# A change to a kernel

A Trainium2 kernel in Tile for eight cores. Each change is traced through the code before it is run; then its result is given, and at the end why.

## The inputs

From the reference program:

~~~python
D_MODEL = 1024
BATCH = 1
SEQ = 512
DEPTH = 2
CHUNK = 64
EPS = 1e-6
NEG_INF = -1e30
ATTN_HEADS = 8
ATTN_KV_HEADS = 2
ATTN_GROUP = ATTN_HEADS // ATTN_KV_HEADS
ATTN_HEAD_DIM = 64
ATTN_WIDTH = ATTN_HEADS * ATTN_HEAD_DIM
ATTN_KV_WIDTH = ATTN_KV_HEADS * ATTN_HEAD_DIM
WINDOW = 128
WINDOW_CHUNKS = WINDOW // CHUNK
BAND = WINDOW_CHUNKS * CHUNK
NUM_BUCKETS = 32
MAX_DISTANCE = 128
POOL_WIDTH = D_MODEL // 2
POOL_WINDOWS = (2, 4, 8, 16)
POOL_GROUPS = len(POOL_WINDOWS)
POOL_GROUP_DIM = POOL_WIDTH // POOL_GROUPS
SSM_WIDTH = D_MODEL
SSM_HEAD_DIM = 64
SSM_HEADS = SSM_WIDTH // SSM_HEAD_DIM
SSM_GROUPS = 4
SSM_HEADS_PER_GROUP = SSM_HEADS // SSM_GROUPS
SSM_STATE = 128
SSM_CONV = 4
SSM_CHUNK = CHUNK
SSM_CONV_DIM = SSM_WIDTH + 2 * SSM_GROUPS * SSM_STATE
N_BRANCHES = 3
IN_WIDTH = sum(IN_SPLITS)
kernel_name = "hybrid_gated_streaming_block"
_drawn_inputs = setup_float32
def setup_float32(seed: int = 0) -> dict:
    key = jax.random.key(0)
    ks = jax.random.split(key, 24)
    f32 = jnp.float32
    def nrm(k, shape, sc):
        return jax.random.normal(k, shape, f32) * sc
    dt0 = jnp.exp(jax.random.uniform(ks[12], (DEPTH, SSM_HEADS), f32, float(np.log(1e-3)), float(np.log(1e-1))))
    return {
        'x': nrm(ks[0], (BATCH, SEQ, D_MODEL), 1.0),
        'c': nrm(ks[1], (BATCH, D_MODEL), 1.0),
        'w_ada': nrm(ks[2], (DEPTH, D_MODEL, 3 * D_MODEL), 0.5 * D_MODEL ** -0.5),
        'b_ada': nrm(ks[3], (DEPTH, 3 * D_MODEL), 0.02),
        'norm_w': 1.0 + nrm(ks[4], (DEPTH, D_MODEL), 0.02),
        'w_in': nrm(ks[5], (DEPTH, D_MODEL, IN_WIDTH), D_MODEL ** -0.5),
        'rel_bias': nrm(ks[6], (NUM_BUCKETS, ATTN_HEADS), 0.5),
        'attn_sinks': nrm(ks[7], (DEPTH, ATTN_HEADS), 1.0),
        'pool_w': nrm(ks[8], (DEPTH, POOL_GROUPS, POOL_GROUP_DIM, POOL_GROUP_DIM), POOL_GROUP_DIM ** -0.5),
        'pool_scale': 1.0 + nrm(ks[9], (DEPTH, POOL_WIDTH), 0.1),
        'conv_w': nrm(ks[10], (DEPTH, SSM_CONV, SSM_CONV_DIM), SSM_CONV ** -0.5),
        'conv_b': nrm(ks[11], (DEPTH, SSM_CONV_DIM), 0.02),
        'dt_bias': dt0 + jnp.log(-jnp.expm1(-dt0)),
        'a_log': jnp.log(jax.random.uniform(ks[13], (DEPTH, SSM_HEADS), f32, 1.0, 16.0)),
        'd_skip': 1.0 + nrm(ks[14], (DEPTH, SSM_HEADS), 0.1),
        'ssm_norm_w': 1.0 + nrm(ks[15], (DEPTH, SSM_WIDTH), 0.02),
        'w_pa': nrm(ks[16], (DEPTH, ATTN_WIDTH, D_MODEL), ATTN_WIDTH ** -0.5),
        'w_pb': nrm(ks[17], (DEPTH, POOL_WIDTH, D_MODEL), POOL_WIDTH ** -0.5),
        'w_pc': nrm(ks[18], (DEPTH, SSM_WIDTH, D_MODEL), SSM_WIDTH ** -0.5),
        'w_out': nrm(ks[19], (DEPTH, D_MODEL, D_MODEL), D_MODEL ** -0.5),
        'final_norm_w': 1.0 + nrm(ks[20], (D_MODEL,), 0.02),
    }
def setup_float32(seed=0):
    import zlib
    import numpy as np
    out = dict(_drawn_inputs(seed))
    spreads = {}
    factors = {'norm_w': 6.944,
     'rel_bias': 4.758,
     'attn_sinks': 8.0,
     'pool_scale': 4.02,
     'conv_b': 64.0,
     'd_skip': 200.0,
     'ssm_norm_w': 192.149,
     'final_norm_w': 27.304,
     'a_log': 2.864}
    for name, (base, spread) in spreads.items():
        noise = np.random.default_rng([zlib.crc32(name.encode()), seed]).standard_normal(out[name].shape)
        drawn = base * np.exp(spread * noise) if base else spread * noise
        out[name] = __import__('jax').numpy.asarray(drawn.astype(out[name].dtype))
    for name, factor in factors.items():
        out[name] = (out[name] * factor).astype(out[name].dtype)
    return out
def setup_inputs():
    return {k: jnp.asarray(v).astype(jnp.bfloat16) for k, v in setup_float32(0).items()}
~~~

## The kernel

This version passes the check below. Parts that the changes do not touch are left out, as marked.

~~~python
import numpy as np
import ml_dtypes
from concourse import bass, mybir
AF = mybir.ActivationFunctionType
OP = mybir.AluOpType
AX = mybir.AxisListType
BF = mybir.dt.bfloat16
F32 = mybir.dt.float32
EIGHT = ("core_a", "core_b", "hbm")
ALL = [list(range(8))]
EPS = 1e-6
def input_shard_spec():
    return {
# ... lines 14 to 16 left out
        "rel_bias": (None, EIGHT),
        "attn_sinks": (None, EIGHT),
        "dt_bias": (None, EIGHT),
        "a_log": (None, EIGHT),
        "d_skip": (None, EIGHT),
    }
def _consts():
    i = np.arange(128)
    ident = np.eye(128)
    tri = (i[:, None] <= i[None, :]).astype(np.float64)
    upper = (i[:, None] > i[None, :]).astype(np.float64)
    neg = np.where(i[:, None] > i[None, :], -1e30, 0.0)
    ones = np.ones((128, 128))
    return np.concatenate([ident, tri, upper, neg, ones], axis=1).astype(ml_dtypes.bfloat16)
def _pool_tables():
# ... lines 32 to 34 left out
    for g, w in enumerate((2, 4, 8, 16)):
# ... lines 36 to 48 left out
    b = ret + np.where(n < max_exact, n, large)
    return (np.arange(32)[:, None] == b[None, :]).astype(ml_dtypes.bfloat16)
def kernel(tc, ins, outs):
    nc = tc.nc
    from contextlib import ExitStack
    ET = mybir.EngineType
    with ExitStack() as st:
        sb = st.enter_context(tc.sbuf_pool(name="sb", bufs=1))
        wk = st.enter_context(tc.sbuf_pool(name="wk", bufs=1))
        pp = st.enter_context(tc.psum_pool(name="pp", bufs=1))
        st.enter_context(tc.manual_schedule(engines={ET.PE, ET.Activation, ET.DVE, ET.Pool, ET.SP}))
        _body(tc, nc, ins, outs, sb, wk, pp)
# ... lines 61 to 66 stand in the diff
    def bc3(ap, n, t=64):
        return ap.unsqueeze(2).to_broadcast([ap.shape[0], n, t])
    c_d = nc.inline_tensor(_consts(), name="k_consts")
    pool_d = nc.inline_tensor(_pool_tables(), name="k_pool")
    oh_d = nc.inline_tensor(_bucket_onehot(), name="k_onehot")
    f_d = nc.dram_tensor("k_fscratch", [64, 256], BF)
    ccol = sb.tile([128, 8], BF, name="ccol")
    bcol = sb.tile([128, 2, 3], BF, name="bcol")
    x_rows = sb.tile([64, 1024], BF, name="x_rows")
# ... lines 76 to 81 stand in the diff
    rb = sb.tile([32, 1], BF, name="rb")
    def row_bcast(t, off, n, npart):
        return bass.AP(tensor=t, offset=off, ap=[[0, npart], [1, n]])
    def ada_src(l, h):
# ... lines 86 to 109 stand in the diff
    ones = cst[:, 512:640]
    w_in = ins["w_in"]
    W = []
    pieces = []
    def piece(dst, src):
        pieces.append((dst, src))
    for l in range(2):
        wv = w_in[l].rearrange("(k p) c -> p k c", p=128)
        w = {}
        for nm, n in (("A", 258), ("x", 128), ("BC", 256), ("z", 128), ("gg", 128), ("gl", 384)):
            w[nm] = sb.tile([128, 8, n], BF, name=f"w{nm}{l}")
        w["pool"] = sb.tile([128, 8, 128], BF, name=f"wpool{l}")
        for nm in ("ab", "c", "o"):
            w[nm] = sb.tile([128, 8, 1024], BF, name=f"w{nm}", tag=f"w{nm}")
        W.append(w)
        piece(w["A"][:, :, 192:256], wv[:, :, bass.ds(1280 + pid * 64, 64)])
        piece(w["A"][:, :, 64:192], (wv, 512 + pid4 * 64, 128, 64))
        piece(w["A"][:, :, 256:258], wv[:, :, bass.ds(5376 + pid * 2, 2)])
        piece(w["A"][:, :, 0:64], wv[:, :, bass.ds(pid * 64, 64)])
        piece(w["x"][:], wv[:, :, bass.ds(3328 + pid * 128, 128)])
        piece(w["BC"][:, :, 0:128], wv[:, :, bass.ds(4352 + pid2 * 128, 128)])
        piece(w["BC"][:, :, 128:256], wv[:, :, bass.ds(4864 + pid2 * 128, 128)])
        piece(w["gg"][:], (wv, 768 + pid * 64, 1024, 64))
        piece(w["z"][:], wv[:, :, bass.ds(2304 + pid * 128, 128)])
        for h in range(2):
            piece(w["gl"][:, 4 * h:4 * h + 4], wv[:, 4 * h:4 * h + 4, bass.ds(5392 + pid * 384, 384)])
        piece(w["pool"][64:128], ins["pool_w"][l].rearrange("g (h c) d -> c (g h) d", h=2))
        for p0, nm in ((64, "w_pb"), (0, "w_pa")):
# ... lines 138 to 151 stand in the diff
            if fed[0] >= len(pieces):
                return
            dst, src = pieces[fed[0]]
            fed[0] += 1
            if isinstance(src, tuple):
                wv, off, step, n_ = src
                src = wv[:, :, bass.ds(off, step + n_)].rearrange("p k c -> p k c")
                a = src[:, :, 0:n_]
                b = src[:, :, step:step + n_]
                half = dst.shape[2] // 2
                for d_, s_ in ((dst[:, :, 0:half], a), (dst[:, :, half:], b)):
                    i = nc.sync.dma_start(out=d_, in_=s_)
                    if after is not None:
                        tc.add_manual_dep(i.ins, after.ins.name, SYNC, reason="meter")
                continue
# ... lines 167 to 178 stand in the diff
    r_y = [sb.tile([128, 8, 64], BF, name=f"r_y{l}") for l in range(2)]
    r_g = [sb.tile([128, 8, 192], BF, name=f"r_g{l}") for l in range(2)]
    r_o = sb.tile([128, 8, 512], BF, name="r_o")
    shared = [t[:] for t in r_mod + r_h[0] + r_h[1] + r_ab + r_y + r_g + [r_o]]
    with tc.collective(replica_groups=ALL, shared_outs=shared, sems=13) as cc:
        sem_i = [0]
        def exch(dst, src, **kw):
            sem = cc.sems[sem_i[0]]
            sem_i[0] += 1
            r = cc.remote_dma_broadcast_einops(dst, src, remote_sem=sem, **kw)
            cc.wait_inc(sem, 16, acquire=[dst])
        def gather(dst, src):
            f = "f" if len(src.shape) == 2 else "f g"
            exch(dst, src, repeat=f"R p {f} -> S p R {f}")
        def alltoall(dst, src):
            exch(dst, src, rearrange="R P S F -> S P R F")
        def ps(shape, tag, dt=F32):
            return pp.tile(shape, dt, name=tag, tag=tag, bufs={"mm": 3, "sm": 3, "tp": 2}[tag])
        def mm512():
            return ps([128, 512], "mm")
        def sm512():
            return ps([128, 512], "sm")
        def warm(n):
# ... lines 202 to 207 stand in the diff
        cact = sb.tile([128, 8, 2], BF, name="cact")
        V.tensor_copy(cact[:, :, 0], cf[:])
        V.tensor_tensor(out=cact[:, :, 1], in0=cf[:], in1=cact[:, :, 0], op=OP.subtract)
        mods = {}
        pcol = sb.tile([128, 128], F32, name="pcol")
        def modulation(l):
            mp = ps([128, 3, 2], "tp")
            for j in range(3):
                for k in range(8):
                    T.matmul(mp[:, j, :], lhsT=ada[l][:, k, 128 * j:128 * j + 128], rhs=cact[:, k, :],
                             start=(k == 0), stop=(k == 7))
            ms = wk.tile([128, 3], F32, name=f"ms{l}")
            V.tensor_tensor(out=ms[:], in0=mp[:, :, 0], in1=bcol[:, l, :], op=OP.add)
            i = V.tensor_tensor(out=ms[:], in0=mp[:, :, 1], in1=ms[:], op=OP.add)
            gather(r_mod[l][:], ms[:])
            return i
        def mod_finish(l):
            mt = r_mod[l][:].rearrange("p r j -> p (r j)")
            A = sb.tile([128, 8], F32, name=f"A{l}")
            V.scalar_tensor_tensor(out=A[:], in0=mt[:, 8:16], scalar=1.0, in1=pcol[:, 14 + 8 * l:22 + 8 * l],
                                   op0=OP.add, op1=OP.mult)
            gt = sb.tile([128, 8], F32, name=f"gt{l}")
# ... lines 230 to 240 stand in the diff
                for i, k in enumerate(idx[g]):
                    T.matmul(rp[:, g, :], lhsT=ones, rhs=sq[:, k, :], start=(i == 0), stop=(i == len(idx[g]) - 1))
            return rp
        def rstd_fin(rp, n, cnt):
            lt = wk.tile([128, n, 64], F32, name=f"lt{n}")
            S.activation(lt[:], rp[:], AF.Ln, scale=1.0 / cnt, bias=eps[:, 0:1])
            rs = wk.tile([128, n, 64], F32, name=f"rs{n}")
            S.activation(rs[:], lt[:], AF.Exp, scale=-0.5)
            return rs
        def x_stat():
            sq = wk.tile([128, 8, 64], BF, name="sq")
# ... lines 252 to 264 stand in the diff
            V.tensor_tensor(out=xa[:], in0=xT[:], in1=bc3(A, 8), op=OP.mult)
            for h in range(2):
                hm = slice(4 * h, 4 * h + 4)
                rbc = rs[:].to_broadcast([128, 4, 64])
                emit(h, hm, xa, rbc, shift)
        def emit_h(l):
            def go(h, hm, xa, rbc, shift):
                hs = wk.tile([128, 4, 64], BF, name=f"hs{h}")
                V.tensor_tensor(out=xa[:, hm], in0=xa[:, hm], in1=rbc, op=OP.mult)
                mods["h"] = V.tensor_tensor(out=hs[:], in0=xa[:, hm], in1=bc3(shift[:, hm], 4), op=OP.add)
# ... lines 275 to 312 stand in the diff
            gt = mods[l][2]
            rh = r_h[l]
            def hk(k):
                return rh[k // 4][:, :, k % 4, :]
            def proj(wt, c0, p=None, ks=range(8)):
# ... lines 318 to 327 stand in the diff
                    pv = tmp[b // 2][:, 130 * (b % 2):130 * (b % 2) + 130]
                    for k in ks:
                        for e in range(2):
# ... lines 331 to 337 stand in the diff
            G.memset(Ve[64:128, 0, :], 0.0)
            dtx = wk.tile([128, 4, 2], F32, name="dtx")
            for half in range(2):
                hs_ = slice(2 * half, 2 * half + 2)
                pv = tmp[half][:, 0:260].rearrange("p (b c) -> p b c", b=2)
                V.tensor_tensor(out=dtx[:, hs_, :], in0=pv[:, :, 128:130],
                                in1=bc[:, 2 + 2 * l:4 + 2 * l].unsqueeze(1).to_broadcast([128, 2, 2]), op=OP.add)
            dab = wk.tile([128, 8], F32, name="dab")
            x8 = dtx[:].rearrange("p b h -> p (b h)")
# ... lines 347 to 352 stand in the diff
                S.copy(Vo[:, hs_, :], pv[:, :, 0:64])
# ... lines 354 to 395 stand in the diff
            for b in range(4):
                q0 = qT[:, 128 * b:128 * b + 64]
                q1 = qT[:, 128 * b + 64:128 * b + 128]
                T.matmul(sv[0:64, b, 0:64], lhsT=q0, rhs=kT[:, 128 * b:128 * b + 64], start=False, stop=False)
# ... lines 400 to 409 stand in the diff
            mx = wk.tile([128, 4], F32, name="mx")
            V.tensor_reduce(out=mx[:], in_=sv, op=OP.max, axis=AX.X)
            nm_ = wk.tile([128, 4], F32, name="nm")
            V.tensor_scalar(out=nm_[:], in0=mx[:], scalar1=bc[:, l:l + 1], scalar2=-1.0, op0=OP.max, op1=OP.mult)
            P = wk.tile([128, 4, 128], BF, name="P")
            den = wk.tile([128, 4], F32, name="den")
            for b in range(4):
# ... lines 417 to 454 stand in the diff
                T.matmul(op_[0:64, 128 * b + 64:128 * b + 128], lhsT=Vo[:, b, :], rhs=PT[:, b, 64:128], start=True, stop=True)
            for b in range(4):
                blk = op_[64:128, 128 * b:128 * b + 128]
# ... lines 458 to 509 stand in the diff
                    V.scalar_tensor_tensor(out=run[:, b, hq], in0=run[:, b - 1, hq], scalar=ctot[:, b, h:h + 1],
# ... lines 511 to 529 stand in the diff
            for g in range(4):
                for ho in range(2):
# ... lines 532 to 550 stand in the diff
            sqy = wk.tile([128, 8, 64], BF, name="sq")
            S.activation(sqy[:], ry[:], AF.Square)
            yn = wk.tile([128, 8, 64], BF, name="yn")
            V.tensor_tensor(out=yn[:], in0=ry[:], in1=bc3(pcol[:, 30 + 8 * l:38 + 8 * l], 8), op=OP.mult)
            pa, pb = sm512(), sm512()
            def pab(ms_):
                for m in ms_:
# ... lines 558 to 569 stand in the diff
            mb = wk.tile([128, 8, 64], F32, name="xa")
# ... lines 571 to 578 stand in the diff
                hm = slice(4 * half, 4 * half + 4)
                for mm in range(4):
                    m = 4 * half + mm
                    for r in range(8):
                        T.matmul(pc[:, 64 * mm:64 * mm + 64], lhsT=w["c"][:, r, 128 * m:128 * m + 128], rhs=yn[:, r, :],
                                 start=(r == 0), stop=(r == 7))
                mc = wk.tile([128, 4, 64], F32, name="mc")
# ... lines 586 to 598 stand in the diff
                V.tensor_tensor(out=dx[:], in0=po[h][:, 0:256].rearrange("p (m t) -> p m t", m=4), in1=bc3(gt[:, hm], 4), op=OP.mult)
                V.tensor_tensor(out=xT[:, hm], in0=xT[:, hm], in1=dx[:], op=OP.add)
            rpx = x_stat()
            rsx = rstd_fin(rpx, 1, 1024)
            if l == 0:
# ... lines 604 to 610 stand in the diff
        ot_ps = ps([128, 4, 128], "tp", BF)
        of = wk.tile([128, 8, 64], BF, name="yn")
        def emit_o(h, hm, xa, rbc, shift):
            V.tensor_tensor(out=of[:, hm], in0=xa[:, hm], in1=rbc, op=OP.mult)
            for k in range(4 * h, 4 * h + 4):
                T.transpose(ot_ps[64 * h:64 * h + 64, k % 4, :], of[:, k, :], ident)
        norm_apply(pcol[:, 46:54], None, rsx, emit_o)
        s_o = sb.tile([128, 512], BF, name="s_o")
        V.tensor_copy(s_o[:], ot_ps[:].rearrange("p k d -> p (k d)"))
        gather(r_o[:], s_o[:])
    ov = outs[0][0].rearrange("(r p) (h d) -> h p r d", p=64, h=2)
    for h in range(2):
        nc.sync.dma_start(out=ov[h], in_=r_o[64 * h:64 * h + 64])
~~~

## The check

Each version is built for the chip and then run in the instruction-level simulator with its race detector on. The run must end, and the outputs must be finite and agree with the reference within bounds. A version can fail by a data race, a semaphore race, a deadlock, NaN or inf, wrong values, a read of memory that it has not written, or a refusal by the build. The simulator fills memory that was never written with NaN and refuses most reads of bytes that still belong to an earlier tile. Tile gives a tile its slot at its first write; tiles of one tag take their slots in the order in which the code first writes them, while other ready work may be reordered; a deadlock over slots is found when the kernel is built.

## Change 1, to the kernel above

~~~diff
--- before.py
+++ after.py
@@ -61,6 +61,8 @@
 def _body(tc, nc, ins, outs, sb, wk, pp):
     V, S, G, T = nc.vector, nc.scalar, nc.gpsimd, nc.tensor
     pid = nc.sync.partition_id()
+    pg = nc.gpsimd.partition_id()
+    pg2 = nc.gpsimd.snap(pg // 2)
     pid2 = nc.sync.snap(pid // 2)
     pid4 = nc.sync.snap(pid // 4)
     SYNC = mybir.DependencyInfo(mybir.DependencyClass.Sync, mybir.DependencyReason.DATA)
@@ -76,6 +78,7 @@
     cst = sb.tile([128, 640], BF, name="cst")
     ada = [sb.tile([128, 8, 384], BF, name=f"ada{l}") for l in range(2)]
     rows = sb.tile([128, 128], BF, name="rows")
+    rows2 = sb.tile([32, 128], BF, name="rows2")
     bc_bf = sb.tile([128, 16], BF, name="bc_bf")
     ptab = sb.tile([128, 3, 128], BF, name="ptab")
     oh = sb.tile([32, 256], BF, name="oh")
@@ -86,24 +89,29 @@
         return ins["w_ada"][l].rearrange("(k p) c -> p k c", p=128)[:, 4 * h:4 * h + 4, :]
     S.dma_start(out=ccol[:], in_=ins["c"][0].rearrange("(r f) -> f r", f=128))
     nc.sync.dma_start(out=ada[0][:, 0:4], in_=ada_src(0, 0))
-    nc.sync.dma_start(out=x_rows[:], in_=ins["x"][0])
     nc.sync.dma_start(out=ada[0][:, 4:8], in_=ada_src(0, 1))
     S.dma_start(out=cst[:], in_=c_d[:, :])
+    nc.sync.dma_start(out=x_rows[:], in_=ins["x"][0])
     S.dma_start(out=bcol[:], in_=ins["b_ada"].rearrange("l (r f) -> f l r", f=128))
+    junk = sb.tile([128, 512], BF, name="junk")
+    V.memset(junk[:], 0.0)
     V.memset(rows[:], 0.0)
+    V.memset(rows2[:], 0.0)
     V.memset(bc_bf[:], 0.0)
     eps = sb.tile([128, 1], F32, name="eps")
     V.memset(eps[:], EPS)
-    junk = sb.tile([128, 512], BF, name="junk")
-    V.memset(junk[:], 0.0)
     S.preload_act_table_set("silu_and_others")
     G.dma_start(out=rows[14:30, :], in_=ins["norm_w"].rearrange("l (r f) -> (l r) f", f=128))
     G.dma_start(out=rows[30:46, :], in_=ins["ssm_norm_w"].rearrange("l (r f) -> (l r) f", f=128))
     G.dma_start(out=rows[46:54, :], in_=ins["final_norm_w"].rearrange("(r f) -> r f", f=128))
     for rep in range(2):
         G.dma_start(out=rows[84:100, 64 * rep:64 * rep + 64], in_=ins["pool_scale"].rearrange("l (r f) -> (l r) f", f=64))
-    G.dma_start(out=rb[:], in_=ins["rel_bias"][:, :])
-    G.dma_start(out=oh[:], in_=oh_d[:, :])
+    S.dma_start(out=rb[:], in_=ins["rel_bias"][:, :])
+    S.dma_start(out=oh[:], in_=oh_d[:, :])
+    S.dma_start(out=bc_bf[:, 0:2], in_=row_bcast(ins["attn_sinks"], 0, 2, 128))
+    S.dma_start(out=bc_bf[:, 2:6], in_=row_bcast(ins["dt_bias"], 0, 4, 128))
+    S.dma_start(out=bc_bf[:, 6:10], in_=row_bcast(ins["a_log"], 0, 4, 128))
+    S.dma_start(out=bc_bf[:, 10:14], in_=row_bcast(ins["d_skip"], 0, 4, 128))
     ident = cst[:, 0:128]
     tri = cst[:, 128:256]
     upper = cst[:, 256:384]
@@ -138,14 +146,13 @@
             sv = ins[nm][l].rearrange("(r p) n -> p r n", p=64)
             for h in range(2):
                 piece(w["ab"][p0:p0 + 64, 4 * h:4 * h + 4], sv[:, 4 * h:4 * h + 4])
-        if l == 0:
-            for h in range(2):
-                piece(ada[1][:, 4 * h:4 * h + 4], ada_src(1, h))
         for nm, src in (("c", "w_pc"), ("o", "w_out")):
             sv = ins[src][l].rearrange("(r p) n -> p r n", p=128)
             for h in range(4):
                 piece(w[nm][:, 2 * h:2 * h + 2], sv[:, 2 * h:2 * h + 2])
-    n_l0 = 11 + 1 + 4 + 2 + 8
+        if l == 0:
+            for h in range(2):
+                piece(ada[1][:, 4 * h:4 * h + 4], ada_src(1, h))
     fed = [0]
     def feed(n, after=None):
         for _ in range(n):
@@ -167,12 +174,7 @@
             i = nc.sync.dma_start(out=dst, in_=src)
             if after is not None:
                 tc.add_manual_dep(i.ins, after.ins.name, SYNC, reason="meter")
-    feed(4)
-    offs = (pid * 128, 1024 + pid2 * 128, 1536 + pid2 * 128)
-    for gi in range(3):
-        nc.sync.dma_start(out=rows[54 + 8 * gi:62 + 8 * gi, :],
-                          in_=ins["conv_w"].rearrange("l t c -> (l t) c")[:, bass.ds(offs[gi], 128)])
-        nc.sync.dma_start(out=rows[78 + 2 * gi:80 + 2 * gi, :], in_=ins["conv_b"][:, bass.ds(offs[gi], 128)])
+    feed(2)
     r_mod = [sb.tile([128, 8, 3], F32, name=f"r_mod{l}") for l in range(2)]
     r_h = [[sb.tile([128, 8, 4, 64], BF, name=f"r_h{l}{i}") for i in range(2)] for l in range(2)]
     r_ab = [sb.tile([128, 8, 128], BF, name=f"r_ab{l}") for l in range(2)]
@@ -202,6 +204,7 @@
             p = ps([128, 512], "tp")
             for _ in range(n):
                 T.matmul(p[:], lhsT=junk[:, 0:128], rhs=junk[:], start=True, stop=True)
+        warm(8)
         cf = sb.tile([128, 8], F32, name="cf")
         S.activation(cf[:], ccol[:], AF.Silu)
         S.preload_act_table_set("natural_log_exp_and_others")
@@ -230,11 +233,6 @@
             V.tensor_scalar(out=gt[:], in0=mt[:, 16:24], scalar1=0.5, scalar2=None, op0=OP.mult)
             mods[l] = (A, mt[:, 0:8], gt)
         xT = sb.tile([128, 8, 64], F32, name="xT")
-        warm(4)
-        xt_ps = ps([128, 8, 64], "tp", BF)
-        for k in range(8):
-            T.transpose(xt_ps[:, k, :], x_rows[:, 128 * k:128 * k + 128], ident[0:64, 0:64])
-        V.tensor_copy(xT[:], xt_ps[:])
         def rstd_of(sq, idx, n, cnt):
             rp = ps([128, n, 64], "tp")
             for g in range(n):
@@ -252,13 +250,36 @@
             for h in range(2):
                 S.activation(sq[:, 4 * h:4 * h + 4], xT[:, 4 * h:4 * h + 4], AF.Square)
             return rstd_of(sq, [range(8)], 1, 1024)
-        rp0 = x_stat()
-        rs0 = rstd_fin(rp0, 1, 1024)
         i_mod0 = modulation(0)
         feed(2, i_mod0)
+        xt_ps = ps([128, 8, 64], "tp", BF)
+        for k in range(8):
+            T.transpose(xt_ps[:, k, :], x_rows[:, 128 * k:128 * k + 128], ident[0:64, 0:64])
+        V.tensor_copy(xT[:], xt_ps[:])
         pcol_ps = ps([128, 128], "tp", BF)
         T.transpose(pcol_ps[:], rows[:], ident)
         V.tensor_copy(pcol[:], pcol_ps[:])
+        rp0 = x_stat()
+        rs0 = rstd_fin(rp0, 1, 1024)
+        feed(1, i_mod0)
+        offs = (pg * 128, 1024 + pg2 * 128, 1536 + pg2 * 128)
+        for gi in range(3):
+            G.dma_start(out=rows2[8 * gi:8 * gi + 8, :],
+                        in_=ins["conv_w"].rearrange("l t c -> (l t) c")[:, bass.ds(offs[gi], 128)])
+            G.dma_start(out=rows2[24 + 2 * gi:26 + 2 * gi, :], in_=ins["conv_b"][:, bass.ds(offs[gi], 128)])
+        F_ps = ps([64, 256], "tp")
+        T.matmul(F_ps[:], lhsT=rb[:, 0:1].to_broadcast([32, 64]), rhs=oh[:], start=True, stop=True)
+        F_sb = sb.tile([64, 256], BF, name="F_sb")
+        S.copy(F_sb[:], F_ps[:])
+        S.dma_start(out=f_d[:, :], in_=F_sb[:])
+        bias = sb.tile([128, 4, 128], BF, name="bias")
+        def toep(off, n):
+            return bass.AP(tensor=f_d, offset=off, ap=[[255, 64], [1, n]])
+        b1 = sb.tile([128, 128], BF, name="b1")
+        S.dma_start(out=b1[0:64, 0:64], in_=toep(127, 64))
+        S.dma_start(out=b1[0:64, 64:128], in_=toep(63, 64))
+        S.dma_start(out=b1[64:128, 0:128], in_=toep(63, 128))
+        warm(8)
         mod_finish(0)
         def norm_apply(A, shift, rs, emit):
             xa = wk.tile([128, 8, 64], F32, name="xa")
@@ -275,38 +296,26 @@
                 gather(r_h[l][h][:], hs[:])
             return go
         norm_apply(mods[0][0][:], mods[0][1], rs0, emit_h(0))
-        feed(3, mods["h"])
-        warm(8)
-        S.dma_start(out=bc_bf[:, 0:2], in_=row_bcast(ins["attn_sinks"], 0, 2, 128))
-        S.dma_start(out=bc_bf[:, 2:6], in_=row_bcast(ins["dt_bias"], 0, 4, 128))
-        S.dma_start(out=bc_bf[:, 6:10], in_=row_bcast(ins["a_log"], 0, 4, 128))
-        for l in range(2):
-            for h in range(2):
-                S.dma_start(out=bc_bf[64 * h:64 * h + 64, 10 + l:11 + l], in_=row_bcast(ins["d_skip"], 2 * l + h, 1, 64))
+        feed(2, mods["h"])
         nc.sync.dma_start(out=ptab[:], in_=pool_d[bass.ds(pid2, 1)].rearrange("g p a b -> (g p) a b"))
+        warm(6)
+        pcol2_ps = ps([128, 32], "tp", BF)
+        T.transpose(pcol2_ps[:], rows2[:], ident[0:32, 0:32])
+        pcol2 = sb.tile([128, 32], F32, name="pcol2")
+        V.tensor_copy(pcol2[:], pcol2_ps[:])
         bc = sb.tile([128, 16], F32, name="bc")
         V.tensor_copy(bc[:], bc_bf[:])
         negA = sb.tile([128, 4], F32, name="negA")
         S.activation(negA[:], bc[:, 6:10], AF.Exp)
         V.tensor_scalar(out=negA[:], in0=negA[:], scalar1=-1.0, scalar2=None, op0=OP.mult)
-        F_ps = ps([64, 256], "tp")
-        T.matmul(F_ps[:], lhsT=rb[:, 0:1].to_broadcast([32, 64]), rhs=oh[:], start=True, stop=True)
-        F_sb = sb.tile([64, 256], BF, name="F_sb")
-        V.tensor_copy(F_sb[:], F_ps[:])
-        S.dma_start(out=f_d[:, :], in_=F_sb[:])
-        bias = sb.tile([128, 4, 128], BF, name="bias")
-        def toep(off, n):
-            return bass.AP(tensor=f_d, offset=off, ap=[[255, 64], [1, n]])
-        b1 = sb.tile([128, 128], BF, name="b1")
-        S.dma_start(out=b1[0:64, 0:64], in_=toep(127, 64))
-        S.dma_start(out=b1[0:64, 64:128], in_=toep(63, 64))
-        S.dma_start(out=b1[64:128, 0:128], in_=toep(63, 128))
         G.tensor_copy(bias[:], b1[:].unsqueeze(1).to_broadcast([128, 4, 128]))
         G.memset(bias[0:64, 0, 64:128], -1e30)
         ddg = []
         for l in range(2):
             dd = sb.tile([128, 128], BF, name=f"ddg{l}")
-            G.tensor_scalar(out=dd[:], in0=ident, scalar1=bc[:, 10 + l:11 + l], scalar2=None, op0=OP.mult)
+            for h in range(2):
+                hp = slice(64 * h, 64 * h + 64)
+                G.tensor_scalar(out=dd[hp], in0=ident[hp], scalar1=bc[hp, 10 + 2 * l + h:11 + 2 * l + h], scalar2=None, op0=OP.mult)
             ddg.append(dd)
         def layer(l):
             w = W[l]
@@ -318,10 +327,11 @@
                 if p is None:
                     p = mm512()
                 for k in ks:
-                    T.matmul(p[:], lhsT=wt[:, k, c0:c0 + 128], rhs=hk(k), start=(k == 0), stop=(k == 7))
+                    proj.last = T.matmul(p[:], lhsT=wt[:, k, c0:c0 + 128], rhs=hk(k), start=(k == 0), stop=(k == 7))
                 return p
             tmp = [sm512(), sm512()]
-            qk, px = mm512(), mm512()
+            qk, px, pB = mm512(), mm512(), mm512()
+            pC = ps([128, 512], "tp")
             for hf in range(2):
                 ks = range(4 * hf, 4 * hf + 4)
                 for b in range(4):
@@ -331,7 +341,12 @@
                             T.matmul(pv[64 * e:64 * e + 64, :], lhsT=rh[hf][:, 2 * b + e, k % 4, :], rhs=w["A"][:, k, 128:258],
                                      start=(k == 0 and b % 2 == 0), stop=(k == 7), skip_group_check=True)
                 proj(w["A"], 0, qk, ks)
+                feed(1, proj.last)
                 proj(w["x"], 0, px, ks)
+                proj(w["BC"], 0, pB, ks)
+                feed(1, proj.last)
+                proj(w["BC"], 128, pC, ks)
+            feed(1, proj.last)
             u_tm = wk.tile([128, 4, 64], BF, name="u_tm")
             Vo = wk.tile([128, 4, 64], BF, name="Vo")
             Ve = wk.tile([128, 4, 64], BF, name="Ve")
@@ -347,6 +362,18 @@
             S.activation(dab[:], x8, AF.Abs)
             S.activation(dab[:], dab[:], AF.Exp, scale=-1.0)
             S.activation(dab[:], dab[:], AF.Ln, bias=1.0)
+            dt = wk.tile([128, 4, 2], F32, name="dt")
+            V.scalar_tensor_tensor(out=dt[:].rearrange("p b h -> p (b h)"), in0=x8, scalar=0.0, in1=dab[:], op0=OP.max, op1=OP.add)
+            dA = wk.tile([128, 4, 2], F32, name="dA")
+            V.tensor_tensor(out=dA[:], in0=dt[:], in1=negA[:, 2 * l:2 * l + 2].unsqueeze(1).to_broadcast([128, 4, 2]), op=OP.mult)
+            dh = wk.tile([128, 2, 4, 2], BF, name="dh")
+            V.tensor_copy(dh[:, 0], dA[:])
+            V.tensor_tensor(out=dh[:, 1], in0=dA[:], in1=dh[:, 0], op=OP.subtract)
+            dhv = [dh[:, i].rearrange("p b h -> p (b h)") for i in range(2)]
+            UA = wk.tile([128, 2, 8, 128], BF, name="UA")
+            for i in range(2):
+                G.tensor_tensor(out=UA[:, i], in0=upper.unsqueeze(1).to_broadcast([128, 8, 128]),
+                                in1=dhv[i].unsqueeze(2).to_broadcast([128, 8, 128]), op=OP.mult)
             for half in range(2):
                 hs_ = slice(2 * half, 2 * half + 2)
                 pv = tmp[half][:, 0:260].rearrange("p (b c) -> p b c", b=2)
@@ -354,42 +381,34 @@
                 S.copy(u_tm[:, hs_, :], pv[:, :, 64:128])
             G.tensor_copy(Ve[0:64, :, :], Vo[0:64, :, :])
             G.tensor_copy(Ve[64:128, 1:4, :], Vo[64:128, 0:3, :])
-            dt = wk.tile([128, 4, 2], F32, name="dt")
-            V.scalar_tensor_tensor(out=dt[:].rearrange("p b h -> p (b h)"), in0=x8, scalar=0.0, in1=dab[:], op0=OP.max, op1=OP.add)
-            dA = wk.tile([128, 4, 2], F32, name="dA")
-            V.tensor_tensor(out=dA[:], in0=dt[:], in1=negA[:, 2 * l:2 * l + 2].unsqueeze(1).to_broadcast([128, 4, 2]), op=OP.mult)
-            dh = wk.tile([128, 2, 4, 2], BF, name="dh")
-            V.tensor_copy(dh[:, 0], dA[:])
-            i_dh = V.tensor_tensor(out=dh[:, 1], in0=dA[:], in1=dh[:, 0], op=OP.subtract)
-            feed(3, i_dh)
-            dhv = [dh[:, i].rearrange("p b h -> p (b h)") for i in range(2)]
-            UA = wk.tile([128, 2, 8, 128], BF, name="UA")
-            for i in range(2):
-                G.tensor_tensor(out=UA[:, i], in0=upper.unsqueeze(1).to_broadcast([128, 8, 128]),
-                                in1=dhv[i].unsqueeze(2).to_broadcast([128, 8, 128]), op=OP.mult)
             qT = wk.tile([64, 512], BF, name="qT")
             kT = wk.tile([64, 512], BF, name="kT")
-            V.tensor_scalar(out=qT[:], in0=qk[0:64, :], scalar1=0.125, scalar2=None, op0=OP.mult)
+            S.activation(qT[:], qk[0:64, :], AF.Copy, scale=0.125)
             V.tensor_copy(kT[:], qk[64:128, :])
-            def conv(p, gi):
-                def wc(t):
-                    col = 54 + 8 * gi + 4 * l + t
-                    return pcol[:, col:col + 1]
-                bcl = 78 + 2 * gi + l
+            def conv_a(p, gi):
+                bcl = 24 + 2 * gi + l
+                c3 = 8 * gi + 4 * l + 3
                 acc = wk.tile([128, 512], F32, name=f"acc{gi}")
-                S.activation(acc[:], p[:], AF.Identity, scale=wc(3), bias=pcol[:, bcl:bcl + 1])
+                S.activation(acc[:], p[:], AF.Identity, scale=pcol2[:, c3:c3 + 1], bias=pcol2[:, bcl:bcl + 1])
+                return acc
+            def conv_t(p, acc, gi):
                 for t in (2, 1, 0):
                     sft = 3 - t
-                    i = V.scalar_tensor_tensor(out=acc[:, sft:512], in0=p[:, 0:512 - sft], scalar=wc(t), in1=acc[:, sft:512],
-                                               op0=OP.mult, op1=OP.add)
-                return acc, i
+                    ct = 8 * gi + 4 * l + t
+                    V.scalar_tensor_tensor(out=acc[:, sft:512], in0=p[:, 0:512 - sft], scalar=pcol2[:, ct:ct + 1],
+                                           in1=acc[:, sft:512], op0=OP.mult, op1=OP.add)
             def silu(acc, gi):
                 a = wk.tile([128, 512], BF, name=f"act{gi}")
                 S.activation(a[:], acc[:], AF.Silu)
                 return a
-            pB = proj(w["BC"], 0)
-            acx, i_cx = conv(px, 0)
-            feed(3, i_cx)
+            acx = conv_a(px, 0)
+            conv_t(px, acx, 0)
+            acB = conv_a(pB, 1)
+            acC = conv_a(pC, 2)
+            dsm = ps([128, 3, 8], "tp")
+            for j, m in enumerate((upper, ones, tri)):
+                for i in range(2):
+                    T.matmul(dsm[:, j, :], lhsT=m, rhs=dhv[i], start=(i == 0), stop=(i == 1))
             sp = sm512()
             sv = sp[:].rearrange("p (b j) -> p b j", b=4)
             T.matmul(sp[:], lhsT=ident, rhs=bias[:].rearrange("p b j -> p (b j)"), start=True, stop=False)
@@ -400,10 +419,6 @@
                 if b:
                     T.matmul(sv[0:64, b, 64:128], lhsT=q0, rhs=kT[:, 128 * b - 64:128 * b], start=False, stop=(b == 3))
                 T.matmul(sv[64:128, b, :], lhsT=q1, rhs=kT[:, 128 * b:128 * b + 128], start=False, stop=(b == 3))
-            dsm = ps([128, 3, 8], "tp")
-            for j, m in enumerate((upper, ones, tri)):
-                for i in range(2):
-                    T.matmul(dsm[:, j, :], lhsT=m, rhs=dhv[i], start=(i == 0), stop=(i == 1))
             dec = wk.tile([128, 3, 4, 2], F32, name="dec")
             S.activation(dec[:].rearrange("p a b h -> p a (b h)"), dsm[:], AF.Exp)
             dstate, ctot, eac = dec[:, 0], dec[:, 1], dec[:, 2]
@@ -417,38 +432,41 @@
                 S.activation(P[:, b, :], sv[:, b, :], AF.Exp, bias=nm_[:, b:b + 1], accum_out=den[:, b:b + 1])
             es = wk.tile([128, 4], F32, name="es")
             S.activation(es[:], nm_[:], AF.Exp, bias=bc[:, l:l + 1])
-            pC = proj(w["BC"], 128)
-            acB, i_cB = conv(pB, 1)
-            feed(2, i_cB)
-            V.tensor_tensor(out=den[:], in0=den[:], in1=es[:], op=OP.add)
-            V.reciprocal(den[:], den[:])
-            for b in range(4):
-                V.tensor_scalar(out=P[:, b, :], in0=P[:, b, :], scalar1=den[:, b:b + 1], scalar2=None, op0=OP.mult)
+            conv_t(pB, acB, 1)
+            gg = proj(w["gg"], 0)
+            feed(2, proj.last)
             DC = []
             for h in range(2):
                 p = sm512()
                 for b in range(4):
                     for i in range(2):
-                        T.matmul(p[:, 128 * b:128 * b + 128], lhsT=UA[:, i, 2 * b + h, :], rhs=tri,
-                                 start=(i == 0), stop=(i == 1))
+                        i_d = T.matmul(p[:, 128 * b:128 * b + 128], lhsT=UA[:, i, 2 * b + h, :], rhs=tri,
+                                       start=(i == 0), stop=(i == 1))
                 e = wk.tile([128, 512], BF, name=f"DC{h}")
                 S.activation(e[:], p[:], AF.Exp)
                 DC.append(e)
-            gg = proj(w["gg"], 0)
-            acC, i_cC = conv(pC, 2)
-            feed(2, i_cC)
+            feed(1, i_d)
             S.preload_act_table_set("silu_and_others")
             xa_ = silu(acx, 0)
             Ba = silu(acB, 1)
+            V.tensor_tensor(out=den[:], in0=den[:], in1=es[:], op=OP.add)
+            V.reciprocal(den[:], den[:])
+            for b in range(4):
+                V.tensor_scalar(out=P[:, b, :], in0=P[:, b, :], scalar1=den[:, b:b + 1], scalar2=None, op0=OP.mult)
+            conv_t(pC, acC, 2)
             Ca = silu(acC, 2)
+            zp = proj(w["z"], 0)
+            feed(1, proj.last)
             pt_ps = ps([128, 4, 128], "tp", BF)
             for b in range(4):
                 T.transpose(pt_ps[:, b, :], P[:, b, :], ident)
             PT = wk.tile([128, 4, 128], BF, name="PT")
             V.tensor_copy(PT[:], pt_ps[:])
-            zp = proj(w["z"], 0)
             sgg = wk.tile([128, 512], BF, name="sgg")
             S.activation(sgg[:], gg[:], AF.Silu)
+            tx = ps([128, 4, 128], "tp", BF)
+            for b in range(4):
+                T.transpose(tx[:, b, :], xa_[:, 128 * b:128 * b + 128], ident)
             op_ = sm512()
             for b in range(4):
                 T.matmul(op_[0:64, 128 * b:128 * b + 64], lhsT=Ve[:, b, :], rhs=PT[:, b, 0:64], start=True, stop=True)
@@ -458,52 +476,39 @@
                 T.matmul(blk, lhsT=u_tm[:, b, :], rhs=ptab[:, 0 if b == 0 else 1, :], start=True, stop=(b == 0))
                 if b:
                     T.matmul(blk, lhsT=u_tm[:, b - 1, :], rhs=ptab[:, 2, :], start=False, stop=True)
-            tx = ps([128, 4, 128], "tp", BF)
-            for b in range(4):
-                T.transpose(tx[:, b, :], xa_[:, 128 * b:128 * b + 128], ident)
             tb = ps([128, 4, 128], "tp", BF)
             for b in range(4):
                 T.transpose(tb[:, b, :], Ba[:, 128 * b:128 * b + 128], ident)
             cb = sm512()
             for b in range(4):
-                T.matmul(cb[:, 128 * b:128 * b + 128], lhsT=Ba[:, 128 * b:128 * b + 128], rhs=Ca[:, 128 * b:128 * b + 128],
-                         start=True, stop=True)
-            s_ab = wk.tile([128, 8, 128], BF, name="s_ab")
-            G.memset(s_ab[0:64, :, 64:128], 0.0)
-            V.tensor_tensor(out=s_ab[0:64, :, 0:64], in0=op_[0:64, :].rearrange("p (s t) -> p s t", s=8),
-                            in1=sgg[0:64, :].rearrange("p (s t) -> p s t", s=8), op=OP.mult)
-            i_ab = V.tensor_copy(s_ab[64:128, :, 0:64], op_[64:128, :].rearrange("p (s t) -> p s t", s=8))
-            G.tensor_copy(s_ab[64:128, :, 64:128], sgg[64:128, :].rearrange("p (s t) -> p s t", s=8))
-            alltoall(r_ab[l][:], s_ab[:])
-            feed(2, i_ab)
+                i_c = T.matmul(cb[:, 128 * b:128 * b + 128], lhsT=Ba[:, 128 * b:128 * b + 128], rhs=Ca[:, 128 * b:128 * b + 128],
+                               start=True, stop=True)
+            feed(1, i_c)
             xc = wk.tile([128, 4, 2, 64], BF, name="xc")
             V.tensor_tensor(out=xc[:], in0=tx[:].rearrange("p b (h q) -> p b h q", h=2),
                             in1=dt[:].unsqueeze(3).to_broadcast([128, 4, 2, 64]), op=OP.mult)
             xd = wk.tile([128, 4, 2, 64], BF, name="xd")
             V.tensor_tensor(out=xd[:], in0=xc[:], in1=dstate.unsqueeze(3).to_broadcast([128, 4, 2, 64]), op=OP.mult)
             Bt = wk.tile([128, 4, 128], BF, name="Bt")
-            V.tensor_copy(Bt[:], tb[:])
-            sz = wk.tile([128, 512], BF, name="sz")
-            S.activation(sz[:], zp[:], AF.Silu)
+            S.copy(Bt[:], tb[:])
+            cbm = wk.tile([128, 4, 128], BF, name="cbm")
+            V.tensor_tensor(out=cbm[:], in0=cb[:].rearrange("p (b t) -> p b t", b=4),
+                            in1=tri.unsqueeze(1).to_broadcast([128, 4, 128]), op=OP.mult)
+            Wt = []
+            for h in range(2):
+                wt = wk.tile([128, 512], BF, name=f"Wt{h}")
+                V.tensor_tensor(out=wt[:], in0=cbm[:].rearrange("p b t -> p (b t)"), in1=DC[h][:], op=OP.mult)
+                Wt.append(wt)
+            stp = sm512()
+            for b in range(3):
+                T.matmul(stp[:, 128 * b:128 * b + 128], lhsT=Bt[:, b, :], rhs=xd[:, b].rearrange("p h q -> p (h q)"),
+                         start=True, stop=True)
             s_g = wk.tile([128, 8, 3, 64], BF, name="s_g")
             def gate(j):
                 p = proj(w["gl"], 128 * j)
                 return S.activation(s_g[:, :, j, :], p[:].rearrange("p (s t) -> p s t", s=8), AF.Tanh, scale=0.5)
-            gate(0)
-            cbm = wk.tile([128, 4, 128], BF, name="cbm")
-            V.tensor_tensor(out=cbm[:], in0=cb[:].rearrange("p (b t) -> p b t", b=4),
-                            in1=tri.unsqueeze(1).to_broadcast([128, 4, 128]), op=OP.mult)
-            stp = sm512()
-            for b in range(3):
-                T.matmul(stp[:, 128 * b:128 * b + 128], lhsT=Bt[:, b, :], rhs=xd[:, b].rearrange("p h q -> p (h q)"),
-                         start=True, stop=True)
-            Wt = []
-            for h in range(2):
-                wt = wk.tile([128, 512], BF, name=f"Wt{h}")
-                V.tensor_tensor(out=wt[:], in0=cbm[:].rearrange("p b t -> p (b t)"), in1=DC[h][:], op=OP.mult)
-                Wt.append(wt)
             run = wk.tile([128, 3, 128], F32, name="run")
-            V.tensor_copy(run[:].rearrange("p b q -> p (b q)"), stp[:, 0:384])
+            S.copy(run[:].rearrange("p b q -> p (b q)"), stp[:, 0:384])
             for b in range(1, 3):
                 for h in range(2):
                     hq = slice(64 * h, 64 * h + 64)
@@ -511,19 +516,40 @@
                                            in1=run[:, b, hq], op0=OP.mult, op1=OP.add)
             prev = wk.tile([128, 3, 128], BF, name="prev")
             V.tensor_copy(prev[:], run[:])
+            gate(0)
+            feed(1, proj.last)
+            s_ab = wk.tile([128, 8, 128], BF, name="s_ab")
+            G.memset(s_ab[0:64, :, 64:128], 0.0)
+            V.tensor_tensor(out=s_ab[0:64, :, 0:64], in0=op_[0:64, :].rearrange("p (s t) -> p s t", s=8),
+                            in1=sgg[0:64, :].rearrange("p (s t) -> p s t", s=8), op=OP.mult)
+            S.copy(s_ab[64:128, :, 0:64], op_[64:128, :].rearrange("p (s t) -> p s t", s=8))
+            G.tensor_copy(s_ab[64:128, :, 64:128], sgg[64:128, :].rearrange("p (s t) -> p s t", s=8))
+            alltoall(r_ab[l][:], s_ab[:])
             yp = sm512()
             T.matmul(yp[:], lhsT=ddg[l][:], rhs=xa_[:], start=True, stop=False, skip_group_check=True)
             for b in range(4):
                 for h in range(2):
                     o = yp[64 * h:64 * h + 64, 128 * b:128 * b + 128]
                     T.matmul(o, lhsT=xc[:, b, h, :], rhs=Wt[h][:, 128 * b:128 * b + 128], start=False, stop=False, skip_group_check=True)
-            gate(1)
             zo = sm512()
             for b in range(1, 4):
                 T.matmul(zo[:, 128 * (b - 1):128 * b], lhsT=Ca[:, 128 * b:128 * b + 128], rhs=prev[:, b - 1, :], start=True, stop=True)
+            sz = wk.tile([128, 512], BF, name="sz")
+            S.activation(sz[:], zp[:], AF.Silu)
+            gate(1)
+            feed(1, proj.last)
             ze = wk.tile([128, 3, 2, 64], BF, name="ze")
             V.tensor_tensor(out=ze[:], in0=zo[:, 0:384].rearrange("p (b h q) -> p b h q", b=3, h=2),
                             in1=eac[:, 1:4].unsqueeze(3).to_broadcast([128, 3, 2, 64]), op=OP.mult)
+            for b in range(1, 4):
+                T.matmul(yp[:, 128 * b:128 * b + 128], lhsT=ze[:, b - 1].rearrange("p h q -> p (h q)"), rhs=ident,
+                         start=False, stop=(b == 3), skip_group_check=True)
+            s_y = wk.tile([128, 8, 64], BF, name="s_y")
+            i_y = V.tensor_tensor(out=s_y[:].rearrange("p s t -> p (s t)"), in0=yp[:], in1=sz[:], op=OP.mult)
+            alltoall(r_y[l][:], s_y[:])
+            i_g = gate(2)
+            alltoall(r_g[l][:], s_g[:].rearrange("p s j t -> p s (j t)"))
+            feed(1, i_g)
             rab = r_ab[l]
             mxp = sm512()
             mv = mxp[64:128, :].rearrange("p (r t) -> p r t", r=8)
@@ -532,19 +558,10 @@
                     for hi in range(2):
                         T.matmul(mv[:, 2 * g + ho, :], lhsT=w["pool"][64:128, 2 * g + hi, 64 * ho:64 * ho + 64],
                                  rhs=rab[64:128, 2 * g + hi, 0:64], start=(hi == 0), stop=(hi == 1))
-            for b in range(1, 4):
-                T.matmul(yp[:, 128 * b:128 * b + 128], lhsT=ze[:, b - 1].rearrange("p h q -> p (h q)"), rhs=ident,
-                         start=False, stop=(b == 3), skip_group_check=True)
-            s_y = wk.tile([128, 8, 64], BF, name="s_y")
-            i_y = V.tensor_tensor(out=s_y[:].rearrange("p s t -> p (s t)"), in0=yp[:], in1=sz[:], op=OP.mult)
-            alltoall(r_y[l][:], s_y[:])
-            feed(2, i_y)
             yb = wk.tile([128, 8, 64], BF, name="yb")
             V.tensor_tensor(out=yb[64:128], in0=mv, in1=bc3(pcol[64:128, 84 + 8 * l:92 + 8 * l], 8), op=OP.mult)
             V.tensor_tensor(out=yb[64:128], in0=yb[64:128], in1=rab[64:128, :, 64:128], op=OP.mult)
-            i_g = gate(2)
-            alltoall(r_g[l][:], s_g[:].rearrange("p s j t -> p s (j t)"))
-            feed(2, i_g)
+            feed(1, i_g)
             rg = r_g[l][:].rearrange("p r (j t) -> p (r j) t", j=3)
             ry = r_y[l]
             S.preload_act_table_set("natural_log_exp_and_others")
@@ -558,12 +575,12 @@
                     for r in range(8):
                         T.matmul(pa[:, 64 * m:64 * m + 64], lhsT=w["ab"][0:64, r, 128 * m:128 * m + 128], rhs=rab[0:64, r, 0:64],
                                  start=(r == 0), stop=(r == 7))
-                        T.matmul(pb[:, 64 * m:64 * m + 64], lhsT=w["ab"][64:128, r, 128 * m:128 * m + 128], rhs=yb[64:128, r, :],
+                        pab.last = T.matmul(pb[:, 64 * m:64 * m + 64], lhsT=w["ab"][64:128, r, 128 * m:128 * m + 128], rhs=yb[64:128, r, :],
                                  start=(r == 0), stop=(r == 7))
-            pab(range(0, 4))
             rpy = rstd_of(sqy, [(2 * g, 2 * g + 1) for g in range(4)], 4, 256)
             rs = rstd_fin(rpy, 4, 256)
-            pab(range(4, 8))
+            pab(range(0, 8))
+            feed(2, pab.last)
             V.tensor_tensor(out=yn[:].rearrange("p (g h) t -> p g h t", h=2), in0=yn[:].rearrange("p (g h) t -> p g h t", h=2),
                             in1=rs[:].unsqueeze(2).to_broadcast([128, 4, 2, 64]), op=OP.mult)
             ma = wk.tile([128, 8, 64], F32, name="ma")
@@ -571,8 +588,6 @@
             V.scalar_tensor_tensor(out=ma[:], in0=rg[:, 0:8, :], scalar=1.0, in1=pa[:].rearrange("p (m t) -> p m t", m=8), op0=OP.add, op1=OP.mult)
             V.scalar_tensor_tensor(out=mb[:], in0=rg[:, 8:16, :], scalar=1.0, in1=pb[:].rearrange("p (m t) -> p m t", m=8), op0=OP.add, op1=OP.mult)
             V.tensor_tensor(out=ma[:], in0=ma[:], in1=mb[:], op=OP.add)
-            if l == 0:
-                modulation(1)
             mrg = [wk.tile([128, 4, 64], BF, name=f"mrg{h}") for h in range(2)]
             for half in range(2):
                 pc = mm512()
@@ -586,13 +601,15 @@
                 V.scalar_tensor_tensor(out=mc[:], in0=rg[:, 16 + 4 * half:20 + 4 * half, :], scalar=1.0,
                                        in1=pc[:, 0:256].rearrange("p (m t) -> p m t", m=4), op0=OP.add, op1=OP.mult)
                 i_m = V.tensor_tensor(out=mrg[half][:], in0=mc[:], in1=ma[:, hm, :], op=OP.add)
-            feed(4, i_m)
+            feed(2, i_m)
             po = [mm512(), mm512()]
             for kh in range(2):
                 for m in range(8):
                     for k in range(4 * kh, 4 * kh + 4):
                         T.matmul(po[m // 4][:, 64 * (m % 4):64 * (m % 4) + 64], lhsT=w["o"][:, k, 128 * m:128 * m + 128],
                                  rhs=mrg[kh][:, k % 4, :], start=(k == 0 and m % 4 == 0), stop=(k == 7), skip_group_check=True)
+            if l == 0:
+                feed(4, modulation(1))
             for h in range(2):
                 hm = slice(4 * h, 4 * h + 4)
                 dx = wk.tile([128, 4, 64], F32, name="mc")
@@ -604,7 +621,7 @@
                 mod_finish(1)
                 norm_apply(mods[1][0][:], mods[1][1], rsx, emit_h(1))
                 feed(3, mods["h"])
-                warm(12)
+                warm(10)
             return rsx
         layer(0)
         rsx = layer(1)
~~~

### Trace

1. Hunks in diff order.
 - Registers: `pg`, `pg2` on GpSimd.
 - Tiles and loads: new `rows2` [32,128]; x load moved; `junk` memset moved up; `rb`, `oh` and four `bc_bf` loads go on the Activation queue.
 - `pieces`: the two `ada[1]` pieces move from before `w_pc`/`w_out` to the end of layer 0's list; `n_l0` goes.
 - `feed(4)` becomes `feed(2)`; conv rows leave `rows` for `rows2`, loaded by GpSimd.
 - Prologue: `warm(8)`; the x transpose and `x_stat` move behind `modulation(0)`; `feed(1, i_mod0)` is new; the F/Toeplitz block moves up; `pcol2` is new; `ddg` is built per half from `bc` columns 10 to 13.
 - Layer: `pB` joins tag "mm" and `pC` moves to "tp" early; dt/dA/dh/UA move up; conv is split into `conv_a` and `conv_t`; `dsm`, `gg`, `zp`, `tx` and the gates are reordered; many `feed` calls change.
 - Tail: `pab(range(0, 8))`; `modulation(1)` moves behind the `po` matmuls, called as `feed(4, modulation(1))`; `warm(10)`.

2. `rows2` and `pcol2`. For gi = 0, 1, 2 the conv_w rows are 0:8, 8:16, 16:24 and the conv_b rows 24:26, 26:28, 28:30. `V.memset(rows2[:], 0.0)` writes rows 30 and 31. `T.transpose(pcol2_ps[:], rows2[:], ident[0:32, 0:32])` gives [128,32]. `conv_a` uses `c3 = 8 * gi + 4 * l + 3` (at most 23) and `bcl = 24 + 2 * gi + l` (at most 29), which match. The offsets use `pg`, read on GpSimd, the issuing engine. The remaining `pcol` reads (14 to 53 and 84 to 99) are still loaded into `rows`. Growth is 256 + 128 bytes per partition.

3. `d_skip`. Is column `10 + 2 * l + h` the right one? The load `bc_bf[:, 10:14]` takes elements 0 to 3 of the [2,2] shard, so element 2l+h lands in column 10+2l+h. The removed loads used the same offset, `2 * l + h`. Both operands and the output of `G.tensor_scalar` sit on the same half `hp`, all in SBUF. Closed.

4. "tp", two slots, inside a layer. The first-write order is `pC`, `dsm`, `pt_ps`, `tx`, `tb`, then `rpy`, `mp` (layer 0) and `rpx`. `pt_ps` needs `dsm` released (`S.activation(dec...)`) or `pC` released (`conv_t(pC, acC, 2)`). Both are issued without needing `pt_ps`: on VectorE `conv_t(pC...)` stands before `V.tensor_copy(PT[:], pt_ps[:])`. `tx` takes the other slot. `tb` needs the PT copy or `xc`, neither of which waits on `tb`. No cycle.

5. "mm", three slots: `qk`, `px`, `pB`, then `gg`, `zp`, gate 0, gate 1, gate 2, then pc and po. `gg` takes the slot freed by `qT` (ScalarE) and `kT` (VectorE), both ahead of any reader of `gg`. `zp` follows `conv_t(px, acx, 0)`; gate 0 follows `conv_t(pB, acB, 1)`. Gate 1 needs `gg` released by `sgg`, or `zp` by `sz`, and on ScalarE both precede gate 1's Tanh. No cycle.

6. "sm", three slots: `tmp[0]`, `tmp[1]`, `sp`, DC 0, DC 1, `op_`, `cb`, `stp`, `yp`, `zo`, `mxp`, `pa`, `pb`. DC 0 and DC 1 wait for the `Vo`/`u_tm` copies, which ScalarE runs before the exponentials. `yp` waits for `cbm`, or for the `op_` readers, which are on VectorE before `ze`, the first VectorE op needing `zo`. `pa` and `pb` wait for `ze`, `s_y` or `yb`, all issued earlier. `pC`, `pB`, `qk` and `px` are in different banks, so the interleaved groups do not clear one another's bits; the Trainium skill's PSUM page confines a clearing matmul to its own bank and quadrants.

7. Feeding: does every piece get written before its reader in trace order? `feed` takes one list entry per trip, and a tuple still counts once. Numbering layer 0: A is 1 to 4, x 5, BC 6 and 7, gg 8, z 9, gl 10 and 11, pool 12, ab 13 to 16, c 17 to 20, o 21 to 24, `ada[1]` half 0 is 25, half 1 is 26. The removed constant `11 + 1 + 4 + 2 + 8` is also 26.

8. Running count. `feed(2)`: 2. `feed(2, i_mod0)`: 4. `feed(1, i_mod0)`: 5. `feed(2, mods["h"])`: 7. Layer 0 opens with A, x and BC all present, exactly 7. In the `hf` loop two calls per trip give 9 and 11; the call after the loop gives 12. After `gg` (8, present): `feed(2, proj.last)` gives 14. `feed(1, i_d)`: 15. After `zp`: 16. `feed(1, i_c)`: 17. After gate 0: 18. After gate 1: 19. `feed(1, i_g)`: 20, and the second one: 21. `feed(2, pab.last)`: 23. `feed(2, i_m)`: 25.

9. Readers against that count. Pool (12) is read at 20, ab (16) at 21, c (20) at 23, o (24) at 25: all present. The next line is `feed(4, modulation(1))`. Python evaluates the argument first, so `modulation(1)` is traced with 25 pieces issued. Its loop `for k in range(8)` reads `ada[l][:, k, 128 * j:128 * j + 128]` for j = 0, 1, 2. For k = 0 to 3 the bytes are piece 25, written. For k = 4 to 7 the bytes are `ada[1][:, 4:8]`, piece 26, which only the `feed(4, ...)` body then issues.

10. Does another writer cover `ada[1][:, 4:8]`? The prologue loads only `ada[0]`; no memset of `ada` is printed, and the passages truly left out are the input spec and table builders. In the earlier version `ada[1]` was pieces 17 and 18 and 25 pieces had been issued at `modulation(1)`, so the same total sufficed there. Now it is one short.

11. Could the late DMA still arrive first? It is traced after the matmuls, so it is a later write of the same bytes and waits for them. It also carries `tc.add_manual_dep(i.ins, after.ins.name, SYNC, reason="meter")` on the modulation's last VectorE instruction. The DMA therefore cannot precede the read, on any schedule. The accesses are ordered, so it is not a race, and the matmuls do not wait for the DMA, so it is not a deadlock. `ada1` has its own name in pool `sb`, so nothing earlier occupied it: the bytes are never-written memory, which holds NaN.

12. Layer 1 feeding. After `modulation(1)` the count is 29, then `feed(3, mods["h"])` gives 32, through BC0 of layer 1. BC1 (33) is fed after the first `qk` half, before `proj(w["BC"], 128, pC, ks)`. From 32, layer 1 reaches 50 at `feed(2, i_m)`; o, pieces 47 to 50, is complete before `po`. No second gap.

13. Collective semaphores. Two r_mod, four r_h, two each of r_ab, r_y and r_g, and one r_o make 13, equal to `sems=13`. The order is the same on all cores.

14. Weighing. The slot, index and semaphore changes close. The certain fault is the matmul reading `ada[1][:, 4:8]` in `modulation(1)` before its load has been issued. It would carry NaN into `r_mod[1]` and all of layer 1, but the first thing met is the read of unwritten memory; a report as NaN is the nearest alternative. The forecast is a failure by an unwritten read.

Verdict before the run: it reads memory that it has not written, or goes out of bounds (chance of passing: 4 in 100).

### Result

The version read memory that it had not written, or went out of bounds.

~~~text
concourse.bass_interp.WorkerFailure: Worker process crashed during simulation: 1 (exit code 1), 2 (exit code 1), 3 (exit code 1), 4 (exit code 1), 5 (exit code 1), 7 (exit code 1), 8 (exit code 1)
Worker 1 raised RuntimeError: Attempt to read data for sbuf tensor ada1_114 (id: 11) accessed memory that's uninitialized
(The other workers' errors are in this exception's `raised`, and on stderr.)
~~~

## Trying a fix

Trace steps 9 and 10 found this fault: the message's `ada1_114` is `ada[1]`, whose half `[:, 4:8]` is piece 26, while `modulation(1)` is traced with 25 issued. A repair must issue one more piece before that call; `feed(2, i_m)` is the last place.

~~~diff
--- before.py
+++ after.py
@@ -602,5 +602,5 @@
                                        in1=pc[:, 0:256].rearrange("p (m t) -> p m t", m=4), op0=OP.add, op1=OP.mult)
                 i_m = V.tensor_tensor(out=mrg[half][:], in0=mc[:], in1=ma[:, hm, :], op=OP.add)
-            feed(2, i_m)
+            feed(3, i_m)
             po = [mm512(), mm512()]
             for kh in range(2):
@@ -610,5 +610,5 @@
                                  rhs=mrg[kh][:, k % 4, :], start=(k == 0 and m % 4 == 0), stop=(k == 7), skip_group_check=True)
             if l == 0:
-                feed(4, modulation(1))
+                feed(3, modulation(1))
             for h in range(2):
                 hm = slice(4 * h, 4 * h + 4)
~~~

With `feed(3, i_m)` the count is 26 before `modulation(1)`, so its matmuls wait for both halves of `ada[1]`. `feed(3, modulation(1))` restores 29, and layer 1 starts at 32 as before, reaching its 50 pieces before `po`; the extra trip there returns at once. No tile or semaphore is added. The remaining risk is a fault in layer 1, or wrong values, that the early crash hid. Chance of passing: 85 in 100.

The patched version passed the check.

The run confirms that one more trip before `modulation(1)` cures the fault; the patched version was not run on a chip. The lowered later count keeps layer 1's start at 32 and was not tested alone. Nothing of the change is given up, and no order is added beyond the load that was missing. By the same count, `feed(2, pab.last)` raised by one would also issue piece 26 in time (not run).

## Why change 1 failed

The deciding rule comes from the code: `feed` issues one `pieces` entry per trip, and a matmul waits only for loads traced before it, so an argument of `feed` comes too early for that feed's loads. Before the change the two `ada[1]` entries stood well inside the issued count. A chip would be harmed: by the code's order it multiplies whatever those bytes hold (not run).

The trace in hindsight. Steps 7 to 11 decided it, and a recount agrees with them, and with steps 12 and 13 on layer 1 and the semaphores. Four slips decided nothing. Step 1 says that `pB` joins tag "mm", but the old `pB = proj(w["BC"], 0)` already took its tile from `mm512()`. Step 1 also lists the four `bc_bf` loads as going on the Activation queue, where `S.dma_start` already had loads of the same inputs; they move earlier, and the `d_skip` ones become one. Step 4's "tp" order leaves out the tile of `warm(10)`, written after `rpx` in layer 0. Step 6 puts "the `op_` readers" on VectorE, but one of the two is `S.copy(s_ab[64:128, :, 0:64], op_[64:128, :]...)`, on ScalarE; it is issued before `sz` and gate 1, so the finding of no cycle stands. The result settles step 14's doubt between an unwritten read and NaN: the read was refused first. The patched version passed, which leaves the slot, `rows2` and `d_skip` findings uncontradicted. No deciding step used a left-out line.

To carry over. When a change reorders a list of metered loads or alters the feed counts, recount the entries issued before each reader, and treat a call written as an argument of `feed` as traced before that feed's loads.
